# A change to a kernel

A Trainium2 kernel in Tile. Each change is traced through the code before it is run; then its result is given, and at the end why.

## The reference

~~~python
import math
import jax, jax.numpy as jnp
from jax import lax
import numpy as np
D_MODEL = 2048
BATCH = 1
SEQ = 256
DEPTH = 2
N_MIXERS = 2
N_S5 = (DEPTH + 1) // 2
N_CONV = DEPTH // 2
S5_GROUP = 16
S5_GROUPS = D_MODEL // S5_GROUP
S5_STATE = 64
S5_CHUNK = 128
DT_MIN = 1e-3
DT_MAX = 1e-1
CONV_WIDTH = 31
D_FF = ((8 * D_MODEL + 3 * 256 - 1) // (3 * 256)) * 256
ALPHA = (2 * DEPTH) ** 0.25
BETA = (8 * DEPTH) ** -0.25
LN_EPS = 1e-5
N_MOD = 6
kernel_name = 'hybrid_s5_conformer_conv_deepnorm_adaln'
def layer_norm(x, g, b):
    xf = x.astype(jnp.float32)
    mu = jnp.mean(xf, axis=-1, keepdims=True)
    xc = xf - mu
    var = jnp.mean(xc * xc, axis=-1, keepdims=True)
    return (xc * lax.rsqrt(var + LN_EPS) * g.astype(jnp.float32) + b.astype(jnp.float32)).astype(x.dtype)
def _ssm_combine(e1, e2):
    a1, b1 = e1
    a2, b2 = e2
    return a1 * a2, a2 * b1 + b2
def s5_mixer(u, lam_re, lam_im, log_dt, b_re, b_im, c_re, c_im, d_skip, w_glu):
    f32 = jnp.float32
    bsz, seq, d = u.shape
    lam = lax.complex(lam_re.astype(f32), lam_im.astype(f32))
    dt = jnp.exp(log_dt.astype(f32))[:, None]
    a_bar = jnp.exp(lam * dt)
    b_mat = lax.complex(b_re.astype(f32), b_im.astype(f32))
    b_bar = ((a_bar - 1.0) / lam)[..., None] * b_mat
    c_mat = lax.complex(c_re.astype(f32), c_im.astype(f32))
    steps = jnp.arange(1, S5_CHUNK + 1, dtype=f32)[:, None, None]
    a_pow = jnp.exp(lam * dt * steps)
    a_elems = jnp.broadcast_to(a_bar, (bsz, S5_CHUNK, S5_GROUPS, S5_STATE))
    n_chunks = seq // S5_CHUNK
    u_chunks = u.astype(f32).reshape(bsz, n_chunks, S5_CHUNK, S5_GROUPS, S5_GROUP)
    u_chunks = jnp.transpose(u_chunks, (1, 0, 2, 3, 4))
    def chunk_step(h0, u_c):
        bu = jnp.einsum('btgi,gpi->btgp', u_c.astype(jnp.complex64), b_bar)
        _, h_local = lax.associative_scan(_ssm_combine, (a_elems, bu), axis=1)
        h = h_local + a_pow[None] * h0[:, None]
        y_c = jnp.real(jnp.einsum('btgp,gip->btgi', h, c_mat))
        return h[:, -1], y_c
    h_init = jnp.zeros((bsz, S5_GROUPS, S5_STATE), jnp.complex64)
    _, y = lax.scan(chunk_step, h_init, u_chunks)
    y = jnp.transpose(y, (1, 0, 2, 3, 4)).reshape(bsz, seq, d)
    y = jax.nn.gelu(y + d_skip.astype(f32) * u.astype(f32)).astype(u.dtype)
    vg = y @ w_glu
    return vg[..., :d] * jax.nn.sigmoid(vg[..., d:])
def conv_mixer(u, w_pw1, w_dw, b_dw, g_norm, b_norm, w_pw2):
    d = u.shape[-1]
    ab = u @ w_pw1
    v = ab[..., :d] * jax.nn.sigmoid(ab[..., d:])
    v = lax.conv_general_dilated(
        v, w_dw[:, None, :], window_strides=(1,),
        padding=((CONV_WIDTH - 1, 0),),
        dimension_numbers=('NWC', 'WIO', 'NWC'),
        feature_group_count=d) + b_dw
    v = layer_norm(v, g_norm, b_norm)
    return jax.nn.silu(v) @ w_pw2
def swiglu_ffn(u, w_gu, w_down):
    gu = u @ w_gu
    g, v = jnp.split(gu, 2, axis=-1)
    return (jax.nn.silu(g) * v) @ w_down
def setup_inputs(seed: int = 0) -> dict:
    key = jax.random.key(seed)
    ks = jax.random.split(key, 24)
    f32 = jnp.float32
    D, G, P, I, F, W = D_MODEL, S5_GROUPS, S5_STATE, S5_GROUP, D_FF, CONV_WIDTH
    nrm = lambda k, shape, s: jax.random.normal(k, shape, f32) * s
    n_idx = jnp.arange(P, dtype=f32)
    return {
        'x': nrm(ks[0], (BATCH, SEQ, D), 1.0),
        'c': nrm(ks[1], (BATCH, D), 1.0),
        'ada_w': nrm(ks[2], (DEPTH, D, N_MOD * D), 0.1 * D ** -0.5),
        'ada_b': nrm(ks[3], (DEPTH, N_MOD * D), 0.01),
        'ln_g': 1.0 + nrm(ks[4], (DEPTH, 2, D), 0.01),
        'ln_b': nrm(ks[5], (DEPTH, 2, D), 0.01),
        's5_lam_re': -0.5 + nrm(ks[6], (N_S5, G, P), 0.01),
        's5_lam_im': math.pi * n_idx + nrm(ks[7], (N_S5, G, P), 0.01),
        's5_log_dt': jax.random.uniform(ks[8], (N_S5, G), f32, math.log(DT_MIN), math.log(DT_MAX)),
        's5_b_re': nrm(ks[9], (N_S5, G, P, I), (2 * I) ** -0.5),
        's5_b_im': nrm(ks[10], (N_S5, G, P, I), (2 * I) ** -0.5),
        's5_c_re': nrm(ks[11], (N_S5, G, I, P), (2 * P) ** -0.5),
        's5_c_im': nrm(ks[12], (N_S5, G, I, P), (2 * P) ** -0.5),
        's5_d': nrm(ks[13], (N_S5, D), 1.0),
        's5_w_glu': nrm(ks[14], (N_S5, D, 2 * D), BETA * D ** -0.5),
        'cv_w_pw1': nrm(ks[15], (N_CONV, D, 2 * D), D ** -0.5),
        'cv_w_dw': nrm(ks[16], (N_CONV, W, D), W ** -0.5),
        'cv_b_dw': nrm(ks[17], (N_CONV, D), 0.01),
        'cv_norm_g': 1.0 + nrm(ks[18], (N_CONV, D), 0.01),
        'cv_norm_b': nrm(ks[19], (N_CONV, D), 0.01),
        'cv_w_pw2': nrm(ks[20], (N_CONV, D, D), BETA * D ** -0.5),
        'ffn_w_gu': nrm(ks[21], (DEPTH, D, 2 * F), D ** -0.5),
        'ffn_w_down': nrm(ks[22], (DEPTH, F, D), BETA * F ** -0.5),
    }
def reference(x, c, ada_w, ada_b, ln_g, ln_b, s5_lam_re, s5_lam_im, s5_log_dt, s5_b_re, s5_b_im,
              s5_c_re, s5_c_im, s5_d, s5_w_glu, cv_w_pw1, cv_w_dw, cv_b_dw, cv_norm_g, cv_norm_b,
              cv_w_pw2, ffn_w_gu, ffn_w_down):
    c_act = jax.nn.silu(c)
    for i in range(DEPTH):
        mod = c_act @ ada_w[i] + ada_b[i]
        sh_m, sc_m, gt_m, sh_f, sc_f, gt_f = [m[:, None, :] for m in jnp.split(mod, N_MOD, axis=-1)]
        j = i // N_MIXERS
        h = x * (1.0 + sc_m) + sh_m
        if i % N_MIXERS == 0:
            y = s5_mixer(h, s5_lam_re[j], s5_lam_im[j], s5_log_dt[j], s5_b_re[j], s5_b_im[j],
                         s5_c_re[j], s5_c_im[j], s5_d[j], s5_w_glu[j])
        else:
            y = conv_mixer(h, cv_w_pw1[j], cv_w_dw[j], cv_b_dw[j], cv_norm_g[j], cv_norm_b[j], cv_w_pw2[j])
        x = layer_norm(ALPHA * x + (1.0 + gt_m) * y, ln_g[i, 0], ln_b[i, 0])
        h = x * (1.0 + sc_f) + sh_f
        y = swiglu_ffn(h, ffn_w_gu[i], ffn_w_down[i])
        x = layer_norm(ALPHA * x + (1.0 + gt_f) * y, ln_g[i, 1], ln_b[i, 1])
    return x
_drawn_inputs = setup_inputs
def setup_inputs(seed=0):
    import zlib
    import numpy as np
    out = dict(_drawn_inputs(seed))
    spreads = {}
    factors = {'ada_b': 6.92,
     'ln_g': 2.769,
     'ln_b': 2.701,
     's5_lam_re': 64.0,
     's5_lam_im': 64.0,
     's5_log_dt': 64.0,
     's5_b_re': 64.0,
     's5_b_im': 64.0,
     's5_c_re': 64.0,
     's5_c_im': 64.0,
     'cv_b_dw': 8.0,
     'cv_norm_g': 64.0,
     'cv_norm_b': 64.0}
    for name, (base, spread) in spreads.items():
        noise = np.random.default_rng([zlib.crc32(name.encode()), seed]).standard_normal(out[name].shape)
        drawn = base * np.exp(spread * noise) if base else spread * noise
        out[name] = __import__('jax').numpy.asarray(drawn.astype(out[name].dtype))
    for name, factor in factors.items():
        out[name] = (out[name] * factor).astype(out[name].dtype)
    return out
~~~

## The kernel

This version passes the check below. Parts that the changes do not touch are left out, as marked.

~~~python
import math
from contextlib import ExitStack
import numpy as np
import concourse.bass as bass
import concourse.tile as tile
from concourse import mybir
from concourse.masks import make_identity
from concourse._compat import with_exitstack
F32 = mybir.dt.float32
F32R = mybir.dt.float32r
I32 = mybir.dt.int32
AF = mybir.ActivationFunctionType
ALU = mybir.AluOpType
ADD, SUB, MUL = ALU.add, ALU.subtract, ALU.mult
# ... lines 15 to 34 left out
def _pi_pieces(bits, count):
# ... lines 36 to 42 left out
    return pieces + [float(np.float32(rest))]
PI_PIECES = _pi_pieces(8, 4)
class Ops:
# ... lines 46 to 51 left out
    def ts(self, out, a, s1, op0, s2=None, op1=None):
        if op1 is None:
            self.e.tensor_scalar(out=out, in0=a, scalar1=s1, scalar2=None, op0=op0)
        else:
            self.e.tensor_scalar(out=out, in0=a, scalar1=s1, scalar2=s2, op0=op0, op1=op1)
    def tt(self, out, a, b, op):
        return self.e.tensor_tensor(out=out, in0=a, in1=b, op=op)
    def stt(self, out, a, s, b, op0, op1):
        return self.e.scalar_tensor_tensor(out=out, in0=a, scalar=s, in1=b, op0=op0, op1=op1)
    def pow2(self, k):
        t = self.tmp(k.shape, tag="exp7")
        self.ts(t, k, MAGIC + 127.0, ADD)
        u = self.tmp(k.shape, I32, tag="exp8")
        self.ts(u, t.bitcast(I32), 23, ALU.logical_shift_left)
        return u.bitcast(F32)
    def exp(self, out, x):
        sh = x.shape
        xc, kf, r, z, p = (self.tmp(sh, tag=f"exp{i}") for i in range(5))
        self.ts(xc, x, -150.0, ALU.max, 130.0, ALU.min)
        self.ts(kf, xc, 1.4426950408889634, MUL, MAGIC, ADD)
        self.ts(kf, kf, MAGIC, SUB)
        self.stt(r, kf, -0.693359375, xc, MUL, ADD)
        self.stt(r, kf, 2.12194440e-4, r, MUL, ADD)
        self.tt(z, r, r, MUL)
        self.ts(p, r, 1.9875691500e-4, MUL)
        for c in (1.3981999507e-3, 8.3334519073e-3, 4.1665795894e-2, 1.6666665459e-1):
            self.stt(p, p, c, r, ADD, MUL)
        self.stt(p, p, 5.0000001201e-1, z, ADD, MUL)
        self.tt(p, p, r, ADD)
        k1, k2 = self.tmp(sh, tag="exp5"), self.tmp(sh, tag="exp6")
        self.ts(k1, kf, 0.5, MUL, MAGIC, ADD)
        self.ts(k1, k1, MAGIC, SUB)
        self.tt(k2, kf, k1, SUB)
        self.stt(p, p, 1.0, self.pow2(k1), ADD, MUL)
        return self.tt(out, p, self.pow2(k2), MUL)
    def sincos(self, s_out, c_out, x):
        sh = x.shape
        m, kf, r, z, sp, cp = (self.tmp(sh) for _ in range(6))
        self.ts(m, x, 2.0 / math.pi, MUL, MAGIC, ADD)
        self.ts(kf, m, MAGIC, SUB)
        self.stt(r, kf, -PI_PIECES[0], x, MUL, ADD)
        for c in PI_PIECES[1:]:
            self.stt(r, kf, -c, r, MUL, ADD)
        self.tt(z, r, r, MUL)
        self.ts(sp, z, -1.9515295891e-4, MUL, 8.3321608736e-3, ADD)
        self.tt(sp, sp, z, MUL)
        self.stt(sp, sp, -1.6666654611e-1, z, ADD, MUL)
        self.tt(sp, sp, r, MUL)
        self.tt(sp, sp, r, ADD)
        self.ts(cp, z, 2.443315711809948e-5, MUL, -1.388731625493765e-3, ADD)
        self.tt(cp, cp, z, MUL)
        self.stt(cp, cp, 4.166664568298827e-2, z, ADD, MUL)
        self.stt(cp, cp, -0.5, z, ADD, MUL)
        self.ts(cp, cp, 1.0, ADD)
        def shifted(src, op0, n, op1=None, k=None):
            t = self.tmp(sh, I32)
            self.ts(t, src.bitcast(I32), n, op0, k, op1)
# ... lines 109 to 112 left out
        self.ts(r, m, 1.0, ADD)
        neg_c = shifted(r, right, 1)
        d = self.tmp(sh, I32)
        self.tt(d, sp.bitcast(I32), cp.bitcast(I32), xor)
        self.tt(d, d, swap, ALU.bitwise_and)
        for out, u, neg in ((s_out, sp, neg_s), (c_out, cp, neg_c)):
            ui = u.bitcast(I32)
            self.tt(ui, ui, d, xor)
            self.stt(out.bitcast(I32), neg, 31, ui, left, xor)
# ... lines 122 to 126 left out
class S5:
# ... lines 128 to 179 left out
    def turn_mats(self):
        nc, cm = self.nc, self.cm
        for q in range(2):
            src = [n.rearrange("p (n i) -> p i n", i=GI) if q == 0 else n.rearrange("p (i n) -> p i n", i=GI)
                   for n in self.nat[2 * q:2 * q + 2]]
            for h in range(4):
# ... lines 186 to 196 left out
                for r in range(2):
                    nc.scalar.activation(
                        out=cm[:, 2 * q + r, :, 4 * h:4 * h + 4].rearrange("p j i -> p i j"), in_=bv[:, r],
                        func=AF.Copy, scale=-1.0 if q == 1 and r == 1 else 1.0)
                yield
    def prep(self, pp):
# ... lines 203 to 208 left out
        g.tt(t1, lr, lr, MUL)
        g.tt(t2, li, li, MUL)
        g.tt(t1, t1, t2, ADD)
        v.exp(dt, ld)
        ang = v.tmp([P, 4, NPAIR])
        v.tt(x, lr, dt, MUL)
        v.exp(e, x)
        v.tt(ang[:, 0], li, dt, MUL)
        for i in range(1, 4):
            v.ts(ang[:, i], ang[:, 0], 4.0 ** i, MUL)
# ... lines 219 to 223 left out
        v.stt(wt[:, 1::2, 0], im, -2.0, im, MUL, MUL)
        v.ts(wt[:, 1::2, 0], wt[:, 1::2, 0], 1.0, ADD)
        v.stt(wt[:, 1::2, 1], re, 2.0, im, MUL, MUL)
        par = self.par = keep.tile([P, 5, NPAIR], F32, name="par")
        rho, cfr, cfi, ar, ai = (par[:, i, :] for i in range(5))
        for i in range(2):
            p, x, y = (z.rearrange(o, a=2, h=2) for z, o in (
                (self.ap[:, i], "p (t h a) -> p t a h"), (e, "p (t a h) -> p t a h"), (wt[:, 0, i], "p (t a h) -> p t a h")))
            self.ready = v.tt(p, x, y, MUL)
        g.tt(ar, e, wt[:, 0, 0], MUL)
        g.tt(ai, e, wt[:, 0, 1], MUL)
        self.rho = rho
        v.tt(rho, e, e, MUL)
        over = keep.tile([P, 2, 16, 32], F32, tag="tq", name="lq", bufs=2).rearrange("p a b c -> p (a b c)").rearrange("p (a j) -> p a j", j=NPAIR)
        for i, l in enumerate((lr, li)):
            g.tt(over[:, i], l, rec, MUL)
        self.lam = [over[:, i] for i in range(2)]
    def factors(self):
# ... lines 242 to 246 left out
        v.ts(am1, ar, 1.0, SUB)
        for out, x, y in zip(t, (am1, ai, ai, am1), (lr, li, lr, li)):
            last = v.tt(out, x, y, MUL)
        with self.tc.issue_after(last.ins):
            v.tt(cfr, t[0], t[1], ADD)
            v.tt(cfi, t[2], t[3], SUB)
    def matrices(self, q, engines):
# ... lines 254 to 263 left out
        def tt(out, a, b, op):
            self.made = eng.tensor_tensor(out=out, in0=a, in1=b, op=op)
# ... lines 266 to 268 left out
        steps = ((c[0:2], ap, 0, (SUB, ADD)), (c[2:4], (cfr, cfi), 2, (ADD, SUB)), (m[2:4], (ar, ai), 4, (ADD, SUB)))
        for eng, ((re, im), (fr, fi), o, sign) in zip(engines, steps):
            tt(u[0], re, fr, MUL)
            tt(u[1], im, fi, MUL)
            tt(u[2], im, fr, MUL)
            tt(u[3], re, fi, MUL)
            tt(m[o], u[0], u[1], sign[0])
            tt(m[o + 1], u[2], u[3], sign[1])
# ... lines 277 to 284 left out
    def double(self, t, w, j, xt, yt, npair, v):
# ... lines 286 to 293 left out
        parts = [(xs, src, f[0], MUL), (ys, src, f[1], MUL),
                 (t[:, 0, :, n:2 * n], xt[:, 0, :, 0:n], yt[:, 1, :, 0:n], SUB),
# ... lines 296 to 299 left out
    def tables(self, ct, behind=()):
# ... lines 301 to 305 left out
        for i in behind:
# ... lines 307 to 314 left out
        for i in behind:
# ... lines 316 to 335 left out
    def weights_out(self, ct, skip, behind):
# ... lines 337 to 339 left out
        with self.tc.issue_after(behind.ins):
            nc.scalar.mul(dd, self.ident, skip)
            for par in range(2):
                ps = slice(64 * par, 64 * par + 64)
                nc.scalar.copy(out=mc[ps, 0:4, :, par], in_=qc[ps, :, 4 * k:4 * k + 4])
                nc.scalar.activation(out=mc[ps, 4:6, :, par], in_=qc[ps, 0:3:2, 4 * k:4 * k + 4], func=AF.Copy, scale=-1.0)
# ... lines 346 to 366 left out
    def scan(self, ct, pin, tab, between):
# ... lines 368 to 383 left out
        v.tensor_tensor(out=pf[:, :, 1:3], in0=xf[:, :, 3::-3], in1=pf[:, :, 1:3], op=SUB)
# ... lines 385 to 413 left out
):
# ... lines 415 to 430 left out
        at = 0
# ... lines 432 to 471 left out
        at = 0
# ... lines 473 to 476 left out
    class Later:
        def __init__(self):
            self.now, self.todo = 0, []
        def put(self, units, fn):
            self.todo.append((self.now + units, fn))
        def tick(self):
            self.now += 1
            due = [t for t in self.todo if t[0] <= self.now]
            self.todo = [t for t in self.todo if t[0] > self.now]
            for _, fn in due:
# ... lines 487 to 490 left out
    later, turning = Later(), Later()
    def queue_behind(instructions):
        st = ExitStack()
        for i in instructions:
            st.enter_context(tc.issue_after(i.ins))
        return st
    def plus_one(j):
        return 0.0 if j in (0, 3) else 1.0
    def ada_block(layer, j, c0, n, loads=()):
        acc = auxp.tile([P, 512], F32, tag="ada", name="ada", bufs=1)[:, :n]
        kn = 2048 // n
        for u in range(NCH // kn):
            r = loads[u] if u < len(loads) else load_unit(ada_w[layer], kn * u, kn, [(j * D + c0, n)])
            for k in range(kn):
                kk = kn * u + k
                nc.tensor.matmul(acc[32 * (k % 4):32 * (k % 4) + 32, :], c_rep[:, kk, :], r[:, k, :], start=kk < 4, stop=kk >= NCH - 4)
            if kk == NCH - 1:
                part = tp.tile([P, 528], F32, tag="adas", name="adas", bufs=1)[:, :512][:, :n]
                nc.scalar.copy(out=part, in_=acc)
            yield
        nb, ch = n // P, c0 // P
        tr = aux("adat")
        for b in range(nb):
            nc.tensor.transpose(tr[:, b * P:(b + 1) * P], part[:, b * P:(b + 1) * P], ident)
        sums = tr[:, 1:1 + nb]
        with queue_behind([s5.ready] + (newest.marks if layer else [])):
            nc.vector.tensor_reduce(
                out=sums, in_=tr[:, :n].rearrange("p (b q r) -> p b q r", q=4, r=32)[:, :, :, 0], axis=mybir.AxisListType.X, op=ADD)
        nc.vector.scalar_tensor_tensor(
            out=mod[layer][:, j, ch:ch + nb], in0=sums, scalar=plus_one(j), in1=ab_col[layer][:, 16 * j + ch:16 * j + ch + nb], op0=ADD, op1=ADD)
    class AdaQueue:
        def __init__(self, parts):
            self.todo = [(l, j, b, k) for l, j, b in parts for k in range(NCH if b == 0 else NCH // 2)]
            self.credit = 0.0
            self.rate = 0.0
            self.hold = False
            self.due, self.behind = [], False
        def run(self, marks=()):
            due, self.due = self.due, []
            with queue_behind([*marks, *held_back]):
                for fn in due:
                    fn()
        def tick(self):
            self.credit = min(self.credit + self.rate, 1.5)
            while self.credit >= 1.0 and not self.hold:
                self.credit -= 1.0
                self.due.append(self.step())
        def finish(self, layer, j):
            self.run()
            while any(t[:2] == (layer, j) for t in self.todo):
                self.step()()
            later.flush()
        def step(self):
            if not self.todo:
                return lambda: None
            layer, j, b0, k = self.todo.pop(0)
            nb = 4 - b0
            rows, n = 4 // nb, 512 * nb
            r = rawp.tile([P, 4, 512], F32, tag="raw", name="rawa").rearrange("p a b -> p (a b)").rearrange("p (k n) -> p k n", n=n)
            nc.sync.dma_start(
                r, ada_w[layer, k * rows * P:(k + 1) * rows * P, j * D + 512 * b0:(j + 1) * D].rearrange("(k p) n -> p k n", p=P))
            return lambda: self.add(layer, j, b0, k, r)
        def add(self, layer, j, b0, k, r):
            nb = 4 - b0
            rows, n = 4 // nb, 512 * nb
            if k == 0:
                self.acc = sp_ada.tile([P, D], F32, tag="adaacc", name="adaacc")
            acc = self.acc[:, :n]
            for i in range(rows):
                kk = rows * k + i
                if kk == 0:
                    nc.vector.tensor_scalar(out=acc, in0=r[:, 0], scalar1=c_act[:, 0:1], scalar2=None, op0=MUL)
                else:
                    nc.vector.scalar_tensor_tensor(out=acc, in0=r[:, i], scalar=c_act[:, kk:kk + 1], in1=acc, op0=MUL, op1=ADD)
            if kk < NCH - 1:
                return
            h = 32 * nb
            def total():
                ps = auxp.tile([P, 512], F32, tag="ada", name="adar", bufs=1)
                for b in range(nb):
                    nc.tensor.matmul(ps[32 * b:32 * b + 32, :], ones[:, 0:32], acc[:, 512 * b:512 * b + 512], start=True, stop=True)
                part = tp.tile([P, 528], F32, tag="adas", name="adas", bufs=1)[:, :512]
                nc.scalar.copy(out=part[:h], in_=ps[:h])
                later.put(1, lambda: turned(part))
            def turned(part):
                tr = aux("adat")
                for b in range(4):
                    nc.tensor.transpose(tr[:, b * h:(b + 1) * h], part[:h, b * P:(b + 1) * P], ident[:h, :h])
                nc.vector.scalar_tensor_tensor(
                    out=mod[layer][:, j, 4 * b0:].rearrange("p (b c) -> p c b", c=4),
                    in0=tr[:, :4 * h].rearrange("p (c b r) -> p c b r", b=nb, r=32)[:, :, :, 0],
                    scalar=plus_one(j), in1=ab_col[layer][:, 16 * j + 4 * b0:16 * j + 16].rearrange("p (b c) -> p c b", c=4),
                    op0=ADD, op1=ADD)
            later.put(1, total)
    def inverse_std(v, y, hv, t):
        v.ts(hv, hv, 0.0, ALU.max, 0.5 * LN_EPS, ADD)
        v.ts(y.bitcast(I32), hv.bitcast(I32), -0.5, MUL, float(0x5F3759DF - 2 ** 22 - 2 ** 31) + 0.04 * 2 ** 23, ADD)
        v.tt(t, y, y, MUL)
        v.tt(t, t, hv, MUL)
        v.stt(y, t, 1.5849, y, SUB, MUL)
        c = 1.5 ** 0.2
        v.tt(t, y, y, MUL)
        v.tt(t, t, hv, MUL)
        v.stt(hv, t, 5.0 * c ** 2 / 3.0, t, SUB, MUL)
        v.stt(y, hv, 1.25 * c ** 4, y, ADD, MUL)
    class Stats:
        def __init__(self, name, sp, halves=False):
            self.sp, self.halves, self.behind, self.then = sp, halves, [], None
            self.s = sp.tile([P, 2, 2, SEQ], F32, tag="lns", name=name + "_s", bufs=1)
        def begin(self, z):
            b = aux("shift")
            for k in range(2):
                nc.tensor.matmul(b[:, :SEQ], ones_m, z[:, k], start=k == 0, stop=k == 1)
            self.shift = self.sp.tile([P, SEQ], F32, tag="lnshift", name="shift", bufs=1)
            nc.scalar.copy(out=self.shift, in_=b[:, :SEQ])
            self.move(z)
        def move(self, z):
            nc.vector.tensor_tensor(out=z, in0=z, in1=bc(self.shift, 1, z.shape[1]), op=SUB)
        def add(self, i, z):
            sq = self.sp.tile([P, 2, SEQ], F32, tag="lnsq", name="lnsq", bufs=2)
            if i == 7 and self.halves:
                self.tail = z, sq
                self.marks = [nc.scalar.activation(out=sq[:, k], in_=z[:, k], func=AF.Square) for k in range(2)]
                return
            nc.scalar.activation(out=sq, in_=z, func=AF.Square)
            s = self.s
            if i == 0:
                self.first = (z, sq)
                return
            a, b = self.first or (s[:, 0], s[:, 1])
            self.first = None
            nc.vector.tensor_tensor(out=s[:, 0], in0=a, in1=z, op=ADD)
            if i == 6 and self.halves:
                self.behind = [lambda: nc.vector.tensor_tensor(out=s[:, 1], in0=b, in1=sq, op=ADD),
                               lambda: nc.vector.tensor_tensor(out=s[:, :, 0], in0=s[:, :, 0], in1=s[:, :, 1], op=ADD)]
            elif i < 7:
                nc.vector.tensor_tensor(out=s[:, 1], in0=b, in1=sq, op=ADD)
            else:
                self.tail = [(64, sq[:, 0]), (64, sq[:, 1])]
        def last(self, k, z):
            if k == 0:
# ... lines 632 to 634 left out
        def finish(self, fill=None):
# ... lines 636 to 645 left out
            if fill:
                with queue_behind([mm]):
                    next(fill)
            t, hv = (sp.tile([P, 64], F32, tag=n, name=n, bufs=1) for n in ("lnt", "lnhv"))
# ... lines 650 to 652 left out
            nc.scalar.activation(out=t, in_=b[:, 0:64], func=AF.Square, scale=math.sqrt(0.5) / D)
            v.stt(hv, b[:, 64:P], 0.5 / D, t, MUL, SUB)
            inverse_std(v, y, hv, t)
            end = v.stt(yr[:, 1], b[:, 0:64], 1.0 / D, y, MUL, MUL)
            if self.then:
                with queue_behind([end]):
# ... lines 659 to 663 left out
            if fill:
                with queue_behind([mm]):
                    next(fill)
            return r
    def normal(z, r):
        n = z.shape[1]
        nc.vector.tensor_tensor(out=z, in0=z, in1=bc(r[:, :SEQ], 1, n), op=MUL)
        return nc.vector.tensor_tensor(out=z, in0=z, in1=bc(r[:, SEQ:], 1, n), op=SUB)
    class Unit:
        def __init__(self, wp, wsrc, k0, kn, segs, behind=(), raw=None):
# ... lines 674 to 685 left out
            with queue_behind([*behind, *held_back]):
                ks = slice(0, kn * width // 512)
                m1 = nc.scalar.copy(out=hi[:, ks], in_=r[:, ks])
                m2 = nc.vector.tensor_tensor(out=lo[:, ks], in0=r[:, ks], in1=hi[:, ks].bitcast(F32), op=SUB)
            self.marks = [m1, m2]
# ... lines 691 to 695 left out
        def split_lo(self, k):
            m = nc.vector.tensor_tensor(out=self.lo[:, k], in0=self.raw[k], in1=self.hi[:, k].bitcast(F32), op=SUB)
            self.marks = [m, m]
    ready, held_back, newest = [], [], None
    def gemm(wsrc, k0, kch, segs, x2, wp, feed=None, ahead=None, banks=((0, 1), (2, 3)), before={}, acc=None, wide=True, apart=False, step=4):
# ... lines 701 to 703 left out
        for u, u0 in enumerate(units):
            kn = min(step, kch - u0)
            if not feed:
                later.tick()
                ada.tick()
# ... lines 709 to 712 left out
            if not feed:
                ada.run(w.marks[1:] if ada.behind else ())
            if feed:
                if u == 0:
                    with queue_behind(w.marks):
# ... lines 718 to 720 left out
                later.tick()
# ... lines 722 to 725 left out
                if 3 < u < 7:
                    ada.tick()
                    ada.run(ready[-1].marks if ready else ())
# ... lines 729 to 761 left out
    def split(src, hi, lo):
        a = nc.scalar.copy(out=hi, in_=src)
        return a, nc.vector.tensor_tensor(out=lo, in0=src, in1=hi.bitcast(F32), op=SUB)
# ... lines 765 to 783 left out
    def affine(out_, in_, g, b):
        return nc.scalar.activation(out=out_, in_=in_, func=AF.Identity, scale=g, bias=b)
    class Entry:
        def __init__(self, sp, stats, raw, hg, hb, xg, xb):
# ... lines 788 to 790 left out
            for j, v in enumerate((hg, hb)):
                nc.scalar.copy(out=self.hi[:, :, SEQ + j], in_=v)
                nc.vector.tensor_tensor(out=self.lo[:, :, SEQ + j], in0=v, in1=self.hi[:, :, SEQ + j].bitcast(F32), op=SUB)
        def split(self, i):
            for ch in (2 * i, 2 * i + 1):
                g, hi = self.hg[:, ch:ch + 1], self.hi[:, ch, 0:SEQ]
                nc.scalar.mul(hi, X[:, ch], g)
                nc.vector.scalar_tensor_tensor(out=self.lo[:, ch, 0:SEQ], in0=X[:, ch], scalar=g, in1=hi.bitcast(F32), op0=MUL, op1=SUB)
        def back(self, i):
            with queue_behind(newest.marks):
# ... lines 801 to 805 left out
        def make(self, u):
            for i in (2 * u, 2 * u + 1):
# ... lines 808 to 813 left out
                later.put(9 + i, lambda i=i: self.back(i))
            return last
        def panel(self, wsrc, segs, ahead, wp, then):
            sp = self.sp
            acc = [accp.tile([P, 2, SEQ], F32, tag="acc", name="acc").rearrange("p a b -> p (a b)") for _ in range(2)]
            acc += [aux("acc"), auxp.tile([P, 512], F32, tag="ada", name="acc", bufs=1)]
            w = ready.pop(0)
            last = []
            for u in range(4):
# ... lines 823 to 833 left out
                elif u == 2:
                    with queue_behind(w.marks):
# ... lines 836 to 838 left out
                elif u == 3:
                    with queue_behind(w.marks):
                        last = self.make(1)
                        self.less(2)
                later.tick()
# ... lines 844 to 846 left out
            with queue_behind(w.marks):
                last = self.make(2)
                self.less(3)
            held_back[:] = last[:1]
            def final():
                nonlocal last
                with queue_behind(newest.marks):
                    held_back[:] = last = self.make(3)
            def constants():
                held_back.clear()
                cols = sp.tile([P, 4, 2], F32, tag="ecol", name="ecol", bufs=1)
                ts = [sp.tile([P, 2, SEQ], F32, tag="sg", name="sg", bufs=2) for _ in range(2)]
                with queue_behind([*last, *newest.marks]):
                    for m in range(4):
                        v = ts[m // 2][:, m % 2]
# ... lines 862 to 864 left out
                then([(ts[m // 2][:, m % 2], cols[:, m, 1:2], ts[m // 2]) for m in range(4)])
            later.put(4, final)
            turning.put(4, constants)
    def entry_gated(a, b, sp):
        s = sp.tile([P, SEQ], F32, tag="h0", name="h0", bufs=1)
        nc.vector.tensor_scalar(out=b[0], in0=b[0], scalar1=b[1], scalar2=None, op0=SUB)
        nc.scalar.activation(out=s, in_=b[0], func=AF.Sigmoid)
        nc.vector.scalar_tensor_tensor(out=a[0], in0=a[0], scalar=a[1], in1=s, op0=SUB, op1=MUL)
    def residual(y, gt, ch, stats=None, soon=False):
        for k in range(2):
            done = nc.vector.scalar_tensor_tensor(
                out=X[:, ch + k], in0=y[k] if type(y) is tuple else y[:, k], scalar=gt[:, ch + k:ch + k + 1], in1=X[:, ch + k], op0=MUL, op1=ADD)
            if stats and stats.behind:
                with queue_behind([done]):
                    stats.behind.pop(0)()
# ... lines 880 to 882 left out
        if i == 0:
            later.put(1, lambda: stats.begin(z))
            later.put(1, lambda: stats.add(0, z))
            for p in range(1, 8):
                later.put(1 if p == 1 else 2 + p % 2, lambda p=p: stats.move(X[:, 2 * p:2 * p + 2]))
        elif i == 1 and later.todo:
            later.put(1, lambda: stats.add(1, z))
        elif soon:
            later.put(i, lambda: stats.add(i, z))
        else:
            stats.add(i, z)
    def gated(wsrc, off, width, sp, then, entry=None, wide=True, **kw):
        segs = [(off, 256), (width + off, 256)]
        if entry:
            def from_entry(vs):
                for i in range(2):
                    entry_gated(vs[i], vs[2 + i], sp)
                then(vs[0][2])
            entry.panel(wsrc, segs, [(256, 256), (width + 256, 256)], kw["wp"], from_entry)
            ada.credit = -3.0
# ... lines 903 to 908 left out
        if wide:
            turning.put(2, lambda: turned([t[:, 0], t[:, 1]], 0, then))
        else:
            then(t)
    def add_later(ys, gt, ch, stats, sp):
# ... lines 914 to 916 left out
        for i in range(2):
            turning.put(2, lambda i=i: turned(yt, 256 * i, lambda b: residual(b, gt, ch + 2 * i, stats)))
    def gu_cols(f):
        return [(f * P, 256), (DFF + f * P, 256)]
    class Output:
# ... lines 922 to 924 left out
        def start(self):
# ... lines 926 to 930 left out
            later.put(2, lambda: self.rows_hi_hi_lo(raw))
            self.o = X.rearrange("p a b -> p (a b)").rearrange("p (s n) -> p s n", n=512)
            for i in range(0, 6, 2):
                later.put(1 + i // 2, lambda i=i: self.scale(i, "hf"))
                later.put(1 + i // 2, lambda i=i: self.scale(i + 1, "hf"))
                later.put(2 + i // 2, lambda i=i: self.turn(i, (0, 1) if i < 4 else (0,)))
                later.put(2 + i // 2, lambda i=i: self.turn(i + 1, (0, 1) if i < 4 else (0,)))
        def rows_hi_hi_lo(self, raw):
# ... lines 939 to 941 left out
            v.ts(hi, lo, -1.0, MUL, 1.0, ADD)
            nc.scalar.copy(out=gb, in_=raw)
            v.tt(raw, raw, gb.bitcast(F32), SUB)
            v.ts(raw, raw, lo, MUL)
            v.stt(gb, gb.bitcast(F32), hi, raw, MUL, ADD)
        def scale(self, i, tag):
# ... lines 948 to 951 left out
        def bank(self, t, q):
            if (t, q) not in self.banks:
                if (t, q) == (0, 1):
                    b = auxp.tile([P, 512], F32, tag="ada", name="out", bufs=1)
# ... lines 956 to 961 left out
        def turn(self, i, ts):
            for t in ts:
# ... lines 964 to 968 left out
        def finish(self, stats):
            sp, s, (z, sq) = self.sp, stats.s[:, :, 0], stats.tail
            self.scale(6, "sg")
            with queue_behind(stats.marks):
                self.scale(7, "sg")
            with tc.manual_schedule(engines={mybir.EngineType.PE}):
# ... lines 975 to 979 left out
                m, t, hv, y = (sp.tile([P, 2], F32, tag=f"lno{i}", name=f"lno{i}", bufs=1) for i in range(4))
# ... lines 981 to 983 left out
                v.ts(m, b[:, 0:SEQ:P], -1.0 / D, MUL)
                nc.gpsimd.tensor_copy(out=hi, in_=m)
                nc.gpsimd.tensor_tensor(out=ms[:, :, 1], in0=m, in1=hi.bitcast(F32), op=SUB)
                nc.gpsimd.tensor_copy(out=ms[:, :, 0:3:2], in_=bc(hi.bitcast(F32), 2, 2))
                v.stt(t, m, 0.5, m, MUL, MUL)
                v.stt(hv, b[:, SEQ::P], 0.5 / D, t, MUL, SUB)
# ... lines 990 to 996 left out
                inverse_std(v, y, hv, t)
# ... lines 998 to 1009 left out
            for n in (0, 1, 2, 3, 4, 5, 6, 7):
                t, q, cols = place(n)
                bk, o, std = self.bank(t, q), self.o[:, n], y[:, t:t + 1]
                with queue_behind([made] if made else []):
                    if n in (4, 6):
                        nc.scalar.mul(o, bk, std)
                        nc.gpsimd.tensor_tensor(out=o, in0=o, in1=self.b[:, cols], op=ADD)
                    else:
                        made = nc.vector.scalar_tensor_tensor(out=o, in0=bk, scalar=std, in1=self.b[:, cols], op0=MUL, op1=ADD)
            for n in (0, 1, 2, 3, 5, 4, 7, 6):
                t, q, cols = place(n)
                nc.sync.dma_start(ov[t][:, cols], self.o[:, n])
    def ffn(layer, gt, stats, wp, sp, fp, entry, ahead=None, output=None, follow=None):
        f0, out = 0, None
        for part, nf in enumerate((24, 20)):
            f2 = fp.tile([P, 24, 2, SEQ], F32R, tag="f2", name=f"f2{layer}{part}")
            fh, fl = f2[:, :, 0], f2[:, :, 1]
            for f in range(0, nf, 2):
                if f0 + f == 0:
                    def from_entry(vs, f2=f2):
                        for i in range(2):
                            (g, cg, _), (v, cv, t) = vs[i], vs[2 + i]
                            s = sp.tile([P, SEQ], F32, tag="h0", name="h0", bufs=1)
                            nc.vector.tensor_scalar(out=g, in0=g, scalar1=cg, scalar2=None, op0=SUB)
                            nc.scalar.activation(out=s, in_=g, func=AF.Sigmoid)
                            nc.vector.tensor_tensor(out=g, in0=g, in1=s, op=MUL)
                            nc.vector.scalar_tensor_tensor(out=v, in0=v, scalar=cv, in1=g, op0=SUB, op1=MUL)
                        split(t, f2[:, 0:2, 0], f2[:, 0:2, 1])
                    entry.panel(ffn_w_gu[layer], gu_cols(0), gu_cols(2), wp, from_entry)
                    ada.credit = -3.0
                    continue
                acc = gemm(ffn_w_gu[layer], 0, NCH, gu_cols(f0 + f), xh, wp)
                t = sp.tile([P, 2, SEQ], F32, tag="sg", name="fsg", bufs=2)
                for i, gv in enumerate(acc):
                    nc.scalar.activation(out=t[:, i], in_=gv[:, 0], func=AF.Sigmoid)
                    nc.vector.tensor_tensor(out=t[:, i], in0=gv[:, 0], in1=t[:, i], op=MUL)
                    nc.vector.tensor_tensor(out=t[:, i], in0=gv[:, 1], in1=t[:, i], op=MUL)
                turning.put(2, lambda t=t, h=fh[:, f:f + 2], l=fl[:, f:f + 2]: turned([t[:, 0], t[:, 1]], 0, lambda b: split(b, h, l)))
            ada.finish(layer, 5)
            for q in range(4):
                ada.hold = part == 1 and q >= 3
                last = part == 1 and q == 3
                if last and output:
                    output.start()
                if last and follow:
                    out = follow()
                alone = {}
                if last and output:
                    acc = [accp.tile([P, 2, SEQ], F32, tag="acc", name="acc") for _ in range(2)]
                    alone = {"acc": acc + [aux("acc").rearrange("p (a b) -> p a b", b=SEQ)], "banks": ((0, 1), (2,), (3,)), "apart": True}
                ys = gemm(ffn_w_down[layer], f0, nf, [(512 * q, 512)], chunks(f2), wp, ahead=ahead if last else None, wide=not last, **alone)
                if alone:
                    ys = [ys[0], (ys[1][:, 0], ys[2][:, 0])]
                ada.hold = False
                if not last:
                    add_later(ys, gt, 4 * q, stats if part == 1 else None, sp)
                    continue
                for i in range(2):
                    residual(ys[i], gt, 4 * q + 2 * i, stats)
                    if follow:
                        out.split(6 + i)
            f0 += nf
        return out
    h2 = h_all[:, 0:2 * NCH * SEQ].rearrange("p (k a t) -> p k a t", a=2, t=SEQ)
    hh, hl = h2[:, :, 0], h2[:, :, 1]
    xh = chunks(h2)
    parts = [(j, c0, 256) for c0 in (0, 256) for j in (0, 1)] + [(j, 512 * q, 512) for q in range(1, 4) for j in (0, 1)]
    parts += [(2, 512 * q, 512) for q in range(4)] + [(3, 0, 512), (3, 512, 512)]
    n_parts = len(parts)
    block = None
    def ada_turn():
        nonlocal block
        if block and not block[1]:
# ... lines 1083 to 1145 left out
    def gelu(ct, u, y):
        vv, uu = y, u.rearrange("p (t c) -> p t c", t=2)
        def first(behind):
            nc.scalar.activation(out=uu, in_=vv, func=AF.Square, scale=math.sqrt(0.044715))
        def second(behind):
            with queue_behind(behind):
                nc.vector.scalar_tensor_tensor(out=uu, in0=uu, scalar=1.0, in1=vv, op0=ADD, op1=MUL)
            nc.scalar.activation(out=uu, in_=uu, func=AF.Sigmoid, scale=GELU_C)
        def third(behind):
            g = w.tile([P, SEQ], F32, tag="gl", name="gl", bufs=1)
            with queue_behind(behind):
                last = nc.vector.tensor_tensor(out=g.rearrange("p (t c) -> p t c", t=2), in0=uu, in1=vv, op=MUL)
            nc.scalar.copy(out=hh[:, ct], in_=g)
            nc.gpsimd.tensor_tensor(out=hl[:, ct], in0=g, in1=hh[:, ct].bitcast(F32), op=SUB)
# ... lines 1160 to 1178 left out
    def scan(ct, now, y):
        nonlocal held
        turns = list(gelu(*held[:2], y)) if held else []
        def between(*behind):
            if turns:
                turns.pop(0)(behind)
# ... lines 1185 to 1187 left out
    with tc.manual_schedule(engines={mybir.EngineType.PE}):
# ... lines 1189 to 1192 left out
        with queue_behind([s5.last]):
# ... lines 1194 to 1197 left out
        for ct in range(NCH - 1):
# ... lines 1199 to 1208 left out
            with queue_behind([] if ct else [s5.made]):
# ... lines 1210 to 1228 left out
            with queue_behind([s5.last]):
# ... lines 1230 to 1237 left out
    def s5_end():
# ... lines 1239 to 1241 left out
        held_back[:] = [last]
        s5.work_ctx.close()
        s5.mats_ctx.close()
    ada = AdaQueue([(0, 3, 2), (0, 4, 0), (0, 5, 0)] + [(1, j, 0) for j in range(5)] + [(1, 5, 2)])
    def load_vectors():
# ... lines 1247 to 1264 left out
        later.put(4, lambda: turn_vectors(ab, ln, rt))
# ... lines 1266 to 1281 left out
    with mctx:
        sp = mctx.enter_context(tc.tile_pool(name="s", bufs=1, reuse_waits="tile"))
        sp_ada = mctx.enter_context(tc.tile_pool(name="ada", bufs=1, reuse_waits="tile"))
        stats = Stats("ln00", sp)
        def enter(name, stats, i, k, raw, pairs):
            layer, j = (i, 3) if k == 0 else (i + 1, 0)
            ada.finish(layer, j)
            ada.finish(layer, j + 1)
# ... lines 1290 to 1292 left out
            for p in range(pairs):
                later.put(1 + p // 2, lambda p=p: e.split(p))
            return e
        f0ctx = ExitStack()
        bank = auxp.tile([P, 512], F32, tag="ada", name="acc", bufs=1)
        first = {"acc": [b.rearrange("p (a b) -> p a b", b=SEQ) for b in (aux("acc"), bank)], "before": {1: last_scan, 2: lambda: held_back.append(s5.end), 3: s5_end}}
        wide_raws = ExitStack()
        for i in range(8):
# ... lines 1301 to 1313 left out
            if i == 1:
                held_back.clear()
            ada.rate = 1.05
            ada.hold = i == 6
            if i == 0:
                later.put(10, load_vectors)
        ada.hold = False
        entry.split(7)
        stats = Stats("ln01", sp)
        ada.rate, ada.behind = 0.77, True
# ... lines 1324 to 1328 left out
        V = cp.tile([P, NCH, SEQ], F32, name="V")
        LP = WIDTH - 1 + SEQ + 1
        LS = 4 * CONV_G - 4 + SEQ
        pad = [cp.tile([P, 2, LP], F32, name=f"pad{i}") for i in range(2)]
        vpad = [cp.tile([P, 1, LP], F32, name=f"vpad{i}") for i in range(2)]
        for p in pad + vpad:
            nc.vector.memset(p[:, :, :WIDTH - 1], 0.0)
            nc.vector.memset(p[:, :, LP - 1:], 0.0)
        dramp = cvctx.enter_context(tc.tile_pool(name="dram", bufs=1, space=bass.MemoryType.DRAM))
        scr = [dramp.tile([P, 2, LP], F32, name=f"scr{i}") for i in range(8)]
        cstats = Stats("cln", sp)
        ada.rate = 0.25
        done, taps = set(), {}
        def tap_columns(n, cs, r):
            t = turned_rows(f"taps{n}", r, cp)
            for i, c in enumerate(cs):
                taps[c] = t[:, WIDTH * i:WIDTH * (i + 1)]
        for n, cs in enumerate((V_CHUNKS[:4], V_CHUNKS[4:])):
            r = rows_in("taps", [cv_w_dw[0][:, P * c:P * c + P] for c in cs], nc.gpsimd)
            later.put(5, lambda n=n, cs=cs, r=r: tap_columns(n, cs, r))
        def taps_matrix(c):
            lw = cp.tile([P, 4, CONV_G, 32], F32, tag="lw", name="lw", bufs=3)
            return lw, [lambda q=q: taps_rows(c, lw, q) for q in range(4)]
        def taps_rows(c, lw, q):
            for g in range(CONV_G):
                nc.scalar.mul(lw[:, q, g], fold32, wtap[:, g, 4 * c + q:4 * c + q + 1])
        def conv_in(i, t):
            own = {0: 0, 1: 1, 2: 0, 3: 1, 5: 0}
            p, z = pad[i % 2], [pad[i % 2][:, 0], vpad[own[i]][:, 0] if i in own else pad[i % 2][:, 1]]
            for k in range(2):
                nc.scalar.copy(out=z[k][:, WIDTH - 1:LP - 1].rearrange("p (c t) -> p t c", t=2), in_=t[:, k].rearrange("p (t c) -> p t c", t=2))
            ch = 2 * i
            mine = ch + 1 in V_CHUNKS
            vs = [cp.tile([P, 4, LS], F32, tag="vs", name="vs", bufs=3) for _ in range(1 if mine else 2)]
            wait = {0: 5, 6: 2}.get(i, 6)
            def to_scratch():
                nc.sync.dma_start(scr[i][:, :len(vs)], p[:, :len(vs)])
            if i == 6:
                to_scratch()
                later.put(1, lambda: conv_copies(scr[i], vs))
            else:
                later.put(wait - 3, to_scratch)
                later.put(wait - 2, lambda: conv_copies(scr[i], vs))
            for k, v in enumerate(vs):
                lw, rows = taps_matrix(ch + k)
                for q, fn in enumerate(rows):
                    later.put(1 + q * (wait - 1) // 4, lambda fn=fn: behind_newest(fn))
                later.put(wait + k, lambda k=k, v=v, lw=lw: conv_out(ch + k, v, lw))
            if not mine:
                return
            acc = cp.tile([P, SEQ], F32, tag="vacc", name="vacc", bufs=2)
            begin, n = {0: (1, 7), 1: (2, 7), 2: (3, 7), 3: (4, 7), 5: (1, 8), 6: (1, 9)}[i]
            for m in range(0, WIDTH, n):
                js = list(range(m, min(m + n, WIDTH)))
                later.put(begin + m // n, lambda js=js: behind_newest(lambda: conv_taps(ch + 1, acc, z[1], js, 0, js[-1] == WIDTH - 1)))
        def half(k, ahead=None):
            c = 14 + k
            acc = gemm(cv_w_pw1[0], 0, NCH, [(P * c, P), (D + P * c, P)], xh, wp, banks=((1,), (0,)), wide=False, step=8, ahead=ahead)
            s = sp.tile([P, 2, SEQ], F32, tag="sg", name="sg", bufs=2)[:, 0]
            z = pad[1][:, k]
            nc.scalar.activation(out=s, in_=acc[0][:, 0], func=AF.Sigmoid)
            nc.vector.tensor_tensor(
                out=z[:, WIDTH - 1:LP - 1].rearrange("p (c t) -> p t c", t=2), in0=acc[1][:, 0].rearrange("p (t c) -> p t c", t=2),
                in1=s.rearrange("p (t c) -> p t c", t=2), op=MUL)
            v, (lw, rows) = cp.tile([P, 4, LS], F32, tag="vs", name="vs", bufs=3), taps_matrix(c)
            for fn in rows:
                behind_newest(fn)
            if k == 0:
                nc.sync.dma_start(scr[7][:, :1], pad[1][:, :1])
                later.put(1, lambda: conv_copies(scr[7], [v]))
            return z, v, lw
        def conv_end(first, second):
            (_, v0, lw0), (z, v1, lw1) = first, second
            acc0, acc1 = (aux("conv")[:, :SEQ] for _ in range(2))
            conv_groups(acc0, v0, lw0, CONV_G, range(2))
            conv_spread(z, v1)
            coming.split_hi()
# ... lines 1406 to 1411 left out
            nc.vector.scalar_tensor_tensor(out=o, in0=a, scalar=cb_col[:, 14:15], in1=shift, op0=ADD, op1=SUB)
# ... lines 1413 to 1417 left out
        def behind_newest(fn):
            with queue_behind(newest.marks):
                fn()
        def conv_taps(ch, acc, z, js, begin, last):
            w, sums = taps[ch], (acc, V[:, ch])
            pairs = lambda x: x.rearrange("p (c t) -> p c t", t=2)
            for j in js:
# ... lines 1425 to 1429 left out
                elif j == begin + 1:
                    shift = cstats.shift.rearrange("p (t c) -> p c t", t=2)
                    nc.vector.scalar_tensor_tensor(out=pairs(a), in0=pairs(z[:, j:j + SEQ]), scalar=w[:, j:j + 1], in1=shift, op0=MUL, op1=SUB)
# ... lines 1433 to 1442 left out
            if ch == 3:
                nc.vector.tensor_tensor(out=o, in0=pairs(y), in1=cstats.shift.rearrange("p (t c) -> p c t", t=2), op=SUB)
            else:
                nc.scalar.copy(out=o, in_=pairs(y))
            if ch == 1:
                later.put(1, lambda: cstats.begin(V[:, 0:2]))
                later.put(1, lambda: cstats.add(0, V[:, 0:2]))
# ... lines 1450 to 1455 left out
        def conv_copies(s, vs):
            for j in range(4):
                for k, v in enumerate(vs):
                    nc.sync.dma_start(v[32 * j:32 * j + 32], s[:, k, j:j + LS].rearrange("(q r) t -> r q t", q=4))
        def conv_spread(z, vs):
            for q in range(4):
# ... lines 1462 to 1464 left out
                nc.scalar.copy(out=vs[:, q], in_=b)
        def conv_groups(acc, vs, lw, n, part=None):
            for g in part or range(n):
                for q in range(4):
                    nc.tensor.matmul(
                        acc[32 * q:32 * q + 32, :], lw[:, q, g, :], vs[:, q, 4 * g:4 * g + SEQ], start=g == 0, stop=g == n - 1)
        def conv_out(ch, vs, lw):
            acc = aux("conv")[:, :SEQ]
            conv_groups(acc, vs, lw, CONV_G)
# ... lines 1474 to 1477 left out
            nc.vector.scalar_tensor_tensor(
                out=o, in0=a, scalar=cb_col[:, ch:ch + 1], in1=cstats.shift.rearrange("p (t c) -> p c t", t=2), op0=ADD, op1=SUB)
            there(ch)
        for i in range(7):
            ada.hold = i > 5
# ... lines 1483 to 1486 left out
        later.flush()
        spare = [cp.tile([P, 4, CONV_G, 32], F32, tag="lw", name="raw2", bufs=3).rearrange("p a b c -> p (a b c)"),
                 cp.tile([P, 4, LS], F32, tag="vs", name="raw2", bufs=3).rearrange("p a b -> p (a b)")[:, :1024]]
# ... lines 1490 to 1493 left out
        def fill():
# ... lines 1495 to 1500 left out
            for i, b in enumerate(units):
                later.put(3 + i, lambda b=b: next(b, None))
            for b in blocks:
                later.put(7, lambda b=b: next(b, None))
# ... lines 1505 to 1507 left out
        with queue_behind([made]):
            coming.split_lo(0)
        cstats.then = lambda: coming.split_lo(1)
        def swish_by_chunks(r):
# ... lines 1512 to 1521 left out
            def less(ch):
                m = v.tensor_tensor(out=z[ch], in0=z[ch], in1=r[:, SEQ:], op=SUB)
                last.append(nc.scalar.activation(out=h[ch], in_=z[ch], func=AF.Sigmoid, scale=g[:, ch:ch + 1], bias=b[:, ch:ch + 1]))
# ... lines 1525 to 1527 left out
            def high(ch):
                with queue_behind([v.tensor_tensor(out=h[ch], in0=h[ch], in1=y[ch], op=MUL)]):
                    return v.tensor_copy(out=hh[:, ch], in_=h[ch])
            def low(ch):
                return v.tensor_tensor(out=hl[:, ch], in0=h[ch], in1=hh[:, ch].bitcast(F32), op=SUB)
            order = [(times, 0), (less, 0), (linear, 0), (times, 1), (high, 0), (less, 1), (linear, 1), (times, 2), (high, 1), (less, 2), (low, 0), (low, 1),
                     (linear, 2), (times, 3), (high, 2), (less, 3), (linear, 3), (low, 2), (high, 3), (low, 3)]
            for fn, ch in order:
                with queue_behind(made):
# ... lines 1537 to 1539 left out
        def swish(i, r):
# ... lines 1541 to 1547 left out
            for k in range(2):
                ch = 2 * i + k
                gcol, bcol = cg_col[:, ch:ch + 1], cnb_col[:, ch:ch + 1]
                nc.scalar.activation(out=h[:, k], in_=V[:, ch], func=AF.Sigmoid, scale=gcol, bias=bcol)
# ... lines 1552 to 1555 left out
        ada.hold = False
        ada.finish(1, 2)
        stats = Stats("ln10", sp)
        ada.rate, ada.credit = 1.0, 0.0
        f1ctx = ExitStack()
        for q in (0, 2, 3):
            if q == 3:
                ada.hold = True
# ... lines 1564 to 1569 left out
            ada.rate = 0.5
# ... lines 1571 to 1580 left out
        ada.hold = False
        stats = Stats("ln11", sp, halves=True)
        ada.rate = 0.5
        output = Output(sp, ln_gb(1, 1)[0])
# ... lines 1585 to 1604 left out
~~~

## The check

Each version is built for the chip and then run in the instruction-level simulator with its race detector on. The run must end, and the outputs must be finite and agree with the reference within bounds. A version can fail by a data race, a semaphore race, a deadlock, NaN or inf, wrong values, a read of memory that it has not written, or a refusal by the build. The simulator fills memory that was never written with NaN and refuses most reads of bytes that still belong to an earlier tile. Tile gives a tile its slot at its first write; tiles of one tag take their slots in the order in which the code first writes them, while other ready work may be reordered; a deadlock over slots is found when the kernel is built.

## Change 1, to the kernel above

~~~diff
--- before.py
+++ after.py
@@ -584,15 +584,10 @@
             later.put(1, total)
     def inverse_std(v, y, hv, t):
         v.ts(hv, hv, 0.0, ALU.max, 0.5 * LN_EPS, ADD)
-        v.ts(y.bitcast(I32), hv.bitcast(I32), -0.5, MUL, float(0x5F3759DF - 2 ** 22 - 2 ** 31) + 0.04 * 2 ** 23, ADD)
+        nc.scalar.activation(out=y, in_=hv, func=AF.Abs_reciprocal_sqrt, scale=2.0)
         v.tt(t, y, y, MUL)
         v.tt(t, t, hv, MUL)
-        v.stt(y, t, 1.5849, y, SUB, MUL)
-        c = 1.5 ** 0.2
-        v.tt(t, y, y, MUL)
-        v.tt(t, t, hv, MUL)
-        v.stt(hv, t, 5.0 * c ** 2 / 3.0, t, SUB, MUL)
-        v.stt(y, hv, 1.25 * c ** 4, y, ADD, MUL)
+        v.stt(y, t, -1.5, y, ADD, MUL)
     class Stats:
         def __init__(self, name, sp, halves=False):
             self.sp, self.halves, self.behind, self.then = sp, halves, [], None
~~~

### Trace

1. The diff has one hunk, all inside `inverse_std(v, y, hv, t)`.
- The integer seed on `y.bitcast(I32)` is replaced by `nc.scalar.activation(out=y, in_=hv, func=AF.Abs_reciprocal_sqrt, scale=2.0)`, so a ScalarE instruction now writes `y` and reads `hv`.
- The step with 1.5849, the constant `c` and the four operations after it go. One step remains, `v.stt(y, t, -1.5, y, ADD, MUL)`.
- No tile, tag, pool, bank or shape changes. `hv` is no longer overwritten at the end.

2. Is the new ScalarE operand pair legal and ordered? In `Stats.finish`, `hv` is a `[P, 64]` F32 SBUF tile; in `Output.finish`, `hv` and `y` are `[P, 2]` SBUF tiles. ScalarE reads and writes SBUF, and the scale is an immediate. The first line, `v.ts(hv, hv, 0.0, ALU.max, 0.5 * LN_EPS, ADD)`, writes `hv` before the activation reads it. The activation writes `y` before `v.tt(t, y, y, MUL)` reads it. These accesses go through tiles, so Tile derives the semaphores for both crossings. The definition of `y` in `Stats.finish` is left out, but the removed line already wrote the whole view before any read. No unwritten read arises.

3. Could the new ACT instruction close a cycle? Its ACT neighbour in `Stats.finish` is the `AF.Square` that writes `t`, which precedes it by data. The activation waits only on vector work traced earlier: `v.stt(hv, ...)`, then `v.ts(hv, ...)`. `with queue_behind([end])` puts later work behind `end`, which itself follows the activation. In `Output.finish` the manual schedule covers `engines={mybir.EngineType.PE}` only, so ACT is not pinned there. The printed lines form no cycle.

4. Is the function itself usable? The Trainium skill's ScalarE page says `Rsqrt` and `Reciprocal` have known accuracy issues, and that a function takes `func(scale * in + bias)`. It does not list `Abs_reciprocal_sqrt`. A build refusal on that name therefore cannot be excluded, but no printed line shows one. Any seed error of modest size would be reduced by the step that follows.

5. What did the old code return, sign included? Take `hv` = 0.5, which stands for var + eps = 1.
- The bits are 0x3F000000 = 1056964608, and times -0.5 this gives -528482304.
- The constant is 1597463007 - 4194304 - 2147483648 + 335544 = -553879401.
- The sum is about -1082361705, which as int32 bits is just below 0xBF800000 in magnitude: a float near -0.986. The `- 2 ** 31` term makes the seed negative on purpose.
- `t` = 0.972 * 0.5 = 0.486, and `(t - 1.5849) * y` = -1.099 * -0.986 = +1.083. The first step flips the sign.
- Then `t` = 0.587, `hv` = (0.587 - 1.960) * 0.587 = -0.806, and `y` = (-0.806 + 1.729) * 1.083 = +1.00.
So the old result is positive 1/sqrt(var + eps).

6. What does the new code return for the same `hv`? The activation gives 1/sqrt(|2.0 * 0.5|) = +1. Then `t` = 1 * 0.5 = 0.5. The helper `stt(out, a, s, b, op0, op1)` computes (a op0 s) op1 b, so the last line is (0.5 + (-1.5)) * 1 = -1. A Newton step needs 1.5 - t; the code has t - 1.5. The magnitude is right and the sign is reversed. With var + eps = 4, `hv` = 2, the seed is 0.5, `t` = 0.5 and the result is -0.5. The reversal holds for every positive variance.

7. Does a consumer absorb the sign? In `Stats.finish`, `end = v.stt(yr[:, 1], b[:, 0:64], 1.0 / D, y, MUL, MUL)` forms mean * y. `normal` computes z * r minus that product, which becomes -(z - mean)/std. In `Output.finish`, `std = y[:, t:t + 1]` multiplies the bank and `self.b` is added without a sign change. These printed consumers used the positive value in the passing code and are unchanged.

8. Could successive negations cancel? The final LayerNorm gives b - g*n instead of b + g*n for its own input, whatever came before. Earlier ones feed biases, the residual, sigmoids and the gating, which are not odd functions, so their inputs to the last layer change as well. Everything stays finite: `hv` is at least 0.5 * LN_EPS, so the reciprocal root is bounded.

9. Weighing: the reversed sign is certain on every schedule and reaches every output element. The only competitor is a refusal of the unlisted activation name, which is merely possible. Memory order and space raise nothing. The forecast is finite outputs that disagree grossly with the reference.

Verdict before the run: it gives wrong values (chance of passing: 3 in 100).

### Result

The version gave wrong values.

~~~text
output 0 (1, 256, 2048): relative error 1.369e+00 (under 2e-2 is asked for); farthest at (0, 34, 154): -11.103246688842773 for 7.530317783355713
~~~

## Trying a fix

Step 6 found this fault: `v.stt(y, t, -1.5, y, ADD, MUL)` yields t - 1.5 times the seed, the negative root. The finite -11.103246688842773 against 7.530317783355713 and relative error 1.369e+00 fit the reversal, compounded through earlier norms. The step must supply 1.5 - t.

~~~diff
--- before.py
+++ after.py
@@ -587,6 +587,6 @@
         nc.scalar.activation(out=y, in_=hv, func=AF.Abs_reciprocal_sqrt, scale=2.0)
         v.tt(t, y, y, MUL)
-        v.tt(t, t, hv, MUL)
-        v.stt(y, t, -1.5, y, ADD, MUL)
+        v.stt(t, t, -1.0, hv, MUL, MUL)
+        v.stt(y, t, 1.5, y, ADD, MUL)
     class Stats:
         def __init__(self, name, sp, halves=False):
~~~

With `hv` = 0.5 the seed is 1, `t` becomes -0.5 and the result is (-0.5 + 1.5) * 1 = +1, so both callers get the positive root again. The ScalarE seed and the single step stay. No tile or instruction count changes, and `t` is rewritten in place as before. The remaining risk is the seed's accuracy, which one Newton step should reduce well below 2e-2, or a fault that the wrong values hid. Chance of passing: 93 in 100.

The patched version passed the check.

The pass confirms that the positive sign was what the outputs needed, and that the ScalarE seed with one step meets the bound; the patched version was not run on a chip. The patch cures the fault: negating `t` and adding 1.5 supplies the missing sign. It adds no instruction or ordering and gives up no part of the change.

## Why change 1 failed

The deciding rule comes from the code: by `stt(out, a, s, b, op0, op1)` a reversed update keeps a positive root only with a negative seed or a second reversal. The removed integer seed protected these lines: its `- 2 ** 31` sets the sign bit, and the first step turned the result positive. The seed from `AF.Abs_reciprocal_sqrt` is positive, so nothing cancels the minus. The same arithmetic on a chip would give the same reversed sign.

The trace in hindsight. Steps 5 and 6 decided it: the first followed the deliberate negative seed to +1.00, the second found -1 for the same `hv`. Recounted, the constant -553879401, the sum -1082361705, the seed -0.986, 1.083 and 1.00 hold. The result settles the doubt in step 4: the build accepted `AF.Abs_reciprocal_sqrt`, and the simulator ran it. The patched version's pass adds that the seed and one step are accurate enough there; how accurate the function is on a chip was not run and stays open. Step 2 leaned on the left-out definition of `y` in `Stats.finish`, and step 7 on left-out lines between `yr` and `normal`. In `Output.finish`, lines 998 to 1009 after `inverse_std` are left out too; the failing and the passing run bear out that the sign reaches the output. Step 3 says that the activation waits only on vector work, but it also writes `y`, so it may wait for earlier users of those bytes, which in `Stats.finish` are not all printed. Step 8's view that the negations do not simply cancel agrees with the failing run.

To carry over. When an approximate seed is replaced in a root iteration, work one number through the old and the new code with its sign: a reversed update such as `(t - 1.5) * y` is right only if the seed is negative or a second reversal follows.
